# A change to a kernel

A Trainium2 kernel in Tile. Each change is traced through the code before it is run; then its result is given, and at the end why.

## The inputs

From the reference program:

~~~python
D_MODEL = 1024
BATCH = 1
SEQ = 512
DEPTH = 2
DEC_BATCH = 1
DEC_SEQ = 32
PAST_LEN = 1024
CHUNK = 64
Q_BLOCK = 128
MLA_HEADS = 8
MLA_NOPE = 64
MLA_ROPE = 32
MLA_V = 64
MLA_Q_RANK = 256
MLA_KV_RANK = 128
ROPE_BASE = 10000.0
SB_HEADS = 8
SB_DIM = 64
DIFF_HEADS = 4
DIFF_DIM = 64
BRANCH_W = 512
N_BRANCH = 3
D_FF = 2816
CONV_W = 3
EPS = 1e-6
MLA_SCALE = (MLA_NOPE + MLA_ROPE) ** -0.5
SB_SCALE = SB_DIM ** -0.5
DIFF_SCALE = DIFF_DIM ** -0.5
SPLITS = (MLA_Q_RANK, MLA_KV_RANK, MLA_ROPE,
          SB_HEADS * SB_DIM, SB_HEADS * SB_DIM, SB_HEADS * SB_DIM,
          2 * DIFF_HEADS * DIFF_DIM, 2 * DIFF_HEADS * DIFF_DIM, 2 * DIFF_HEADS * DIFF_DIM,
          N_BRANCH * D_MODEL)
N_IN = sum(SPLITS)
SPLIT_IDX = tuple(int(i) for i in np.cumsum(SPLITS)[:-1])
kernel_name = 'hybrid_mla_stickbreak_diffattn_convffn_stream_step'
~~~

The reference program's inputs, by name, type and shape:

~~~text
x_prompt: float32 [1, 512, 1024]
x_sample: float32 [1, 32, 1024]
cache_mla_ckv: float32 [2, 1, 1024, 128]
cache_mla_krope: float32 [2, 1, 1024, 32]
cache_sb_k: float32 [2, 1, 1024, 8, 64]
cache_sb_v: float32 [2, 1, 1024, 8, 64]
cache_diff_k: float32 [2, 1, 1024, 4, 2, 64]
cache_diff_v: float32 [2, 1, 1024, 4, 128]
state_ffn_conv: float32 [2, 1, 2, 2816]
mix_norm_g: float32 [2, 1024]
w_in: float32 [2, 1024, 6560]
mla_q_norm_g: float32 [2, 256]
mla_w_uq: float32 [2, 256, 768]
mla_kv_norm_g: float32 [2, 128]
mla_w_uk: float32 [2, 128, 512]
mla_w_uv: float32 [2, 128, 512]
mla_qn_g: float32 [2, 64]
mla_kn_g: float32 [2, 64]
mla_qr_g: float32 [2, 32]
mla_kr_g: float32 [2, 32]
diff_qn_g: float32 [2, 64]
diff_kn_g: float32 [2, 64]
diff_lambda: float32 [2, 4, 64]
diff_subln_g: float32 [2, 128]
w_br_mla: float32 [2, 512, 1024]
w_br_sb: float32 [2, 512, 1024]
w_br_diff: float32 [2, 512, 1024]
w_out: float32 [2, 1024, 1024]
ffn_norm_g: float32 [2, 1024]
ffn_w_up: float32 [2, 1024, 5632]
ffn_conv_w: float32 [2, 3, 2816]
ffn_conv_b: float32 [2, 2816]
ffn_w_down: float32 [2, 2816, 1024]
~~~

## The kernel

This version passes the check below. Parts that the changes do not touch are left out, as marked.

~~~python
import math
import numpy as np
import concourse.bacc as bacc
import concourse.bass as bass
import concourse.tile as tile
from concourse import mybir
from concourse.bass_utils import run_bass_kernel_spmd
F32 = mybir.dt.float32
F32R = mybir.dt.float32r
AF = mybir.ActivationFunctionType
ALU = mybir.AluOpType
AX = mybir.AxisListType
PSUM = bass.MemoryType.PSUM
# ... lines 14 to 16 left out
TS, TP, PAST = 32, 512, 1024
T = TS + TP
# ... lines 19 to 23 left out
PASSES = ((0, 0), (0, 1), (1, 0))
BR = ("sb", "df", "ml")
NEG = -1.0e30
# ... lines 27 to 34 stand in the diff
    return range(lo, lo + int(GATES[n]) if n < 12 else 24)
def plan():
    out = []
    for l in range(L):
# ... lines 39 to 43 left out
        for u in range(8):
            if u < 7:
                out += unit(*(("sb", u + 1) if u < 3 else ("df", u - 3)))
            else:
# ... lines 48 to 56 stand in the diff
        out += gates(12)
        for m in range(8):
# ... lines 59 to 77 left out
class Sched:
    def __init__(self):
        self.free = dict(pe=0.0, act=0.0, dve=0.0, pool=0.0, dma=0.0)
# ... lines 81 to 86 left out
        self.free[eng] = end
        f.ready = end + LAT
    def spawn(self, gen, ready=None, daemon=False):
        self.fibers.append(Fiber(gen, self.cur.ready if ready is None else ready, daemon))
# ... lines 91 to 96 left out
    def run(self):
        while not all(f.daemon for f in self.fibers + self.waiting):
# ... lines 99 to 121 left out
    def take(self, tag, n=1):
        q = self.tok[tag]
        while len(q) < n:
            yield WAIT
        q.sort()
        for _ in range(n):
            self.cur.ready = max(self.cur.ready, q.pop(0))
        yield
    def give(self, tag, n=1, extra=0.0):
        self.tok[tag] += [self.cur.ready + extra] * n
    def put(self, d, k, v=True):
        d[k] = (v, self.cur.ready)
    def need(self, d, *ks):
        for k in ks:
            while k not in d:
                yield WAIT
        for k in ks:
# ... lines 139 to 145 stand in the diff
        self.raw, self.parts = {}, {}
        self.s.spawn(self.loader(), daemon=True)
        self.s.spawn(self.splitter(), daemon=True)
    def loader(self):
        s, o = self.s, 0
        for key, n in self.plan:
# ... lines 152 to 159 left out
    def splitter(self):
        s, K = self.s, self.K
        for key, n in self.plan:
# ... lines 163 to 166 left out
            raw = self.raw.pop(key)[0]
# ... lines 168 to 173 left out
    def get(self, *key):
        yield from self.s.need(self.parts, key)
        return self.parts.pop(key)[0]
    def get_raw(self, *key):
        yield from self.s.need(self.raw, key)
        return self.raw.pop(key)[0]
# ... lines 180 to 187 stand in the diff
    def __init__(self, tc, a):
        self.tc, self.nc, self.a = tc, tc.nc, a
# ... lines 190 to 193 left out
    def t(self, pool, shape, tag, dt=F32):
        self.nid += 1
        return pool.tile(shape, dt, tag=tag, name=f"{tag}_{self.nid}", bufs=SLOTS[tag])
    def al(self, pool, shape, tag, dt=F32):
        yield from self.s.take(tag)
        return self.t(pool, shape, tag, dt)
    def tf(self):
        return (yield from self.al(self.P, [128, T], "tf"))
# ... lines 202 to 207 left out
    def act(self, out, in_, func, **kw):
        x = sum(1 for v in kw.values() if not isinstance(v, float))
        self.nc.scalar.activation(out=out, in_=in_, func=func, **kw)
        self.s.op("act", 0.833 * self.n(out) + 95 + 93 * x)
    def copy(self, out, in_):
        self.act(out, in_, AF.Copy)
    def tt(self, out, in0, in1, op):
        self.nc.vector.tensor_tensor(out=out, in0=in0, in1=in1, op=op)
        self.s.op("dve", 1.04 * self.n(out) + 65)
# ... lines 217 to 219 left out
    def stt(self, out, in0, scalar, in1, op0, op1):
        self.nc.vector.scalar_tensor_tensor(out=out, in0=in0, scalar=scalar, in1=in1, op0=op0, op1=op1)
        self.s.op("dve", 1.04 * self.n(out) + 65)
    def dcopy(self, out, in_):
        self.nc.vector.tensor_copy(out=out, in_=in_)
        self.s.op("dve", 0.8 * self.n(out) + 65)
    def dscale(self, out, in_, s1, op=ALU.mult, s2=None, op1=None):
        kw = dict(op1=op1) if op1 is not None else {}
        self.nc.vector.tensor_scalar(out=out, in0=in_, scalar1=s1, scalar2=s2, op0=op, **kw)
        self.s.op("dve", 0.52 * self.n(out) + 65)
# ... lines 230 to 232 left out
    def red(self, out, in_, op, negate=False):
        self.nc.vector.tensor_reduce(out=out, in_=in_, op=op, axis=AX.X, negate=negate)
        self.s.op("dve", 1.04 * self.n(in_) + 65)
    def recip(self, out, in_):
        self.nc.vector.reciprocal(out=out, in_=in_)
        self.s.op("dve", 8 * self.n(out) + 65)
    def ttr(self, out, in0, in1, acc):
        self.nc.vector.tensor_tensor_reduce(out=out, in0=in0, in1=in1, op0=ALU.add, op1=ALU.min, scale=-1.0,
                                            scalar=3e38, accum_out=acc)
        self.s.op("dve", 1.04 * self.n(out) + 65)
# ... lines 243 to 249 left out
    def rnd(self, out, src, eng="act"):
# ... lines 251 to 256 left out
    def split(self, x2, src, hi="act"):
        self.rnd(x2[:, 0], src, hi)
        yield
        self.tt(x2[:, 1], src, x2[:, 0].bitcast(F32), ALU.subtract)
        yield
    def mm(self, out, lhsT, rhs, start, stop, chk=True):
        self.nc.tensor.matmul(out=out, lhsT=lhsT, rhs=rhs, start=start, stop=stop, skip_group_check=not chk)
        self.s.op("pe", max(self.n(out) / 2.4 + 2.5, self.n(lhsT) / 1.2))
        self.s.cur.ready -= LAT
# ... lines 266 to 270 left out
    def pe_done(self):
        self.s.cur.ready += LAT + 60
# ... lines 273 to 275 left out
    def z(self, n=1):
        yield from self.s.take("z", n)
        r = [self.t(self.ps, [128, 512], "z") for _ in range(n)]
        return r[0] if n == 1 else r
    def pv(self):
        return (yield from self.al(self.ps, [128, 512], "pv"))
    def gain(self, c, n=1):
        return self.gp[:, c:c + n]
    def cst(self, i):
        return self.cr[:, i * 128:(i + 1) * 128]
    def store(self, out, src):
        self.nc.sync.dma_start(out=out, in_=src)
    def gemm(self, post, KT, lhs, rhs, n=T, chunk=None, wait=None, free=None, both=False):
        hn, tag, s = n // 2, self.gtag, self.s
        box, ws = {}, {}
        def bank(h):
            box["g", h] = yield from self.al(self.ps, [128, 512], tag)
        def part(h, k, seen):
# ... lines 294 to 297 left out
            if wait and not seen:
                yield from wait(k)
# ... lines 300 to 328 left out
    def half(self, box, h, n=T):
# ... lines 330 to 339 left out
    def launch(self, gens, width):
        live = [0]
        def one(g):
            yield from g
            live[0] -= 1
        for g in gens:
            while live[0] >= width:
                yield WAIT
            live[0] += 1
            self.s.spawn(one(g))
            yield
# ... lines 351 to 391 left out
    def group_ms(self, out, c, s2s, n, scale=1.0):
# ... lines 393 to 404 left out
    def proj(self, key, R, post, lasth=False, both=False):
# ... lines 406 to 409 left out
        def wait(k):
# ... lines 411 to 413 left out
        def free(k):
# ... lines 415 to 418 left out
        return lambda: self.gemm(post, 8, lambda w, k, a: w[:, a, k], lambda k, b: R["h", k][0][:, b], T, chunk, wait,
                                 free, both)
    def evac(self, box, R, tag="tf"):
# ... lines 422 to 430 left out
    def evac_copy(self, box, z, n=T):
        for h in range(2):
            g, c = yield from self.half(box, h, n)
            self.copy(z[:, c], g)
            self.unbank(box, h)
            yield
    def group_norm(self, z, c, gcol, n=T):
        sq = (yield from self.tf())[:, :n]
        self.act(sq, z, AF.Square)
        yield
        s2 = (yield from self.al(self.P, [128, 2, T], "tr", F32R))[:, :, :n]
        yield from self.split(s2, sq, "pool")
        yield from self.group_ms(sq, c, [s2], n)
# ... lines 444 to 450 stand in the diff
        u = yield from self.al(self.A, [128, 2, T], "u", F32R)
        yield from self.split(u, z, hi)
        self.s.put(dst, name, u)
    def v_tr(self, dst, z, heads):
        vst = yield from self.al(self.A, [128, 1024], "vst", F32R)
        vn = yield from self.al(self.A, [32, 2, 128], "vn", F32R)
# ... lines 457 to 463 left out
        src = g.rearrange("p (j d) -> p j d", d=d)
# ... lines 465 to 510 left out
        def past():
            self.s.spawn(self.past(dst, "kp", ("kp" + b, l, u)))
            self.s.spawn(self.past(dst, "vp", ("vp" + b, l, u)))
            yield
# ... lines 515 to 517 left out
    def past(self, dst, name, key):
        t = (yield from self.al(self.A, [128, 2176], "pk", F32R))[:, :2048].rearrange("p (s c) -> p s c", s=2)
        raw = yield from self.ws.get_raw(*key)
        for a in (0, 512):
            yield from self.split(t[:, :, a:a + 512], raw[:, a:a + 512])
        self.s.give("ws")
        self.s.put(dst, name, t)
# ... lines 525 to 535 left out
        keys = [(m, b) for m in range(8) for b in range(3)]
# ... lines 537 to 582 left out
    def load_o(self):
        def one(i):
# ... lines 585 to 588 left out
            if i < 2:
                o = yield from self.al(self.P, [128, 2, T], "tr", F32R)
            else:
                o = yield from self.al(self.F, [128, 2, T], "act", F32R)
            yield from self.split(o, t)
            self.s.give("tf")
            self.s.put(self.o, i, o)
        self.s.spawn(self.launch((one(i) for i in range(12)), 4))
    def aw(self, tag, p=128, dt=F32):
# ... lines 598 to 603 stand in the diff
        yield
        for h in range(2):
            r = slice(64 * h, 64 * h + 64)
            self.copy(t[r, :, 32 * h:32 * h + 32], q[r, :, :TS].bitcast(F32))
# ... lines 608 to 612 left out
        self.act(t, t, AF.Exp, scale=-1.0)
        yield
        self.act(t, t, AF.Ln, bias=1.0)
# ... lines 616 to 618 left out
    def sb_sample(self, d, U):
        yield from self.s.need(d, "q", "k", "kp", "vn", "vp")
        k, kp, vp, vn = d["k"][0], d["kp"][0], d["vp"][0], d["vn"][0]
# ... lines 622 to 624 left out
        for kt in range(8):
            for i, (x, y) in enumerate(PASSES):
                self.mm(zp[:, 64 * kt:64 * kt + 64], kp[:, x, 128 * kt:128 * kt + 128], qb[:, y],
                        kt == 0 and i == 0, False, False)
        for i, (x, y) in enumerate(PASSES):
            self.mm(zn, k[:, x, :TS], qb[:, y], i == 0, False, False)
        self.s.give("qbd")
        self.pe_done()
        yield
        t = (yield from self.aw("wp"))[:, :512]
        tn = (yield from self.aw("wp"))[:32, :64]
        yield from self.softplus(zn, tn)
        tn3 = tn.rearrange("p (h q) -> p h q", h=2)
        self.sel(tn3, [[0, 2], [1, 32]], -1)
        yield
        yield from self.softplus(zp, t)
        R = yield from self.aw("w1")
# ... lines 642 to 644 left out
        for kt in range(6, -1, -1):
            o = 64 * kt
            self.ptt(R[:, o:o + 64], R[:, o + 64:o + 128], t[:, o + 64:o + 128], ALU.add)
        yield
        s2 = yield from self.aw("w2")
        yield from self.split(s2[:, :, :512], t)
        n2 = yield from self.al(self.A, [32, 2, 64], "n2", F32R)
        yield from self.split(n2, tn)
        self.s.give("wp", 2)
        for x in range(2):
            self.mm(zp, self.cst(C_TRI), s2[:, x, :512], False, False, False)
        for x in range(2):
            self.mm(zn, self.cst(C_TRI)[:32, :32], n2[:, x], False, x == 1, False)
        self.s.give("n2")
        self.s.give("w2")
        self.pe_done()
        yield
        an = yield from self.al(self.A, [32, 64], "an")
# ... lines 663 to 707 left out
        oa = U["oa"]
# ... lines 709 to 713 left out
    def sb_chain(self, d, U, h, j):
        r = slice(64 * h, 64 * h + 64)
        N = TP - 128 * j
# ... lines 717 to 719 left out
        z = (yield from self.z())[:, :N]
        for i, (x, y) in enumerate(PASSES):
            self.mm(z, k[r, x, c0:c0 + 128], q[r, y, c0:T], i == 0, False, False)
        self.pe_done()
        yield
        t = (yield from self.aw("wp"))[:, :N]
        yield from self.softplus(z, t)
        self.sel(t[:, :128], [[1, 128]], -1)
        yield
# ... lines 729 to 735 stand in the diff
        else:
            sp = (yield from self.aw("w2"))[:, :, :N]
        yield from self.split(sp, t)
        self.s.give("wp")
        self.s.put(U, ("sp", h, j), sp)
        for x in range(2):
            self.mm(z, self.cst(C_TRI), sp[:, x], False, j == 3 and x == 1, False)
        self.pe_done()
        yield
        if j < 3:
            yield from self.s.need(U, *[("sp", h, jj) for jj in range(j + 1, 4)])
# ... lines 747 to 791 left out
    def sb_unit(self, l, u, d):
        U = {}
# ... lines 794 to 805 left out
                yield self.sb_chain(d, U, h, j)
# ... lines 807 to 813 stand in the diff
        yield from self.s.need(d, "q", "k", "kp", "vn", "vp")
        k, kp, vp, vn = d["k"][0], d["kp"][0], d["vp"][0], d["vn"][0]
        qb = yield from self.qbd(d["q"][0])
        E = al[:64, 512:512 + 1056]
        nm = (yield from self.al(self.A, [128, 8], "nm"))[:64]
        pcs = ((0, 512), (512, 512), (1024, 32))
        zs = yield from self.z(3)
# ... lines 821 to 833 left out
        self.act(E, E, AF.Exp, scale=-1.0, bias=nm[:, 3:4], accum_out=nm[:, 4:5])
# ... lines 835 to 860 left out
        p2 = yield from self.aw("w2")
# ... lines 862 to 888 left out
    def df_score(self, d, U, P, i):
        N = 128 * (i + 1)
        yield from self.s.need(d, "q", "k")
        yield from self.s.need(U, "al")
        q, k, al = d["q"][0], d["k"][0], U["al"][0]
        nm = yield from self.al(self.A, [128, 8], "nm")
        ss = [(yield from self.aw("wp"))[:, :N]]
        zs = [z[:, :N] for z in (yield from self.z(2))]
        ss.append((yield from self.aw("w1"))[:, :N])
        for m in range(2):
            r = slice(64 * m, 64 * m + 64)
            for n, (x, y) in enumerate(PASSES):
                self.mm(zs[m], q[r, x, TS + 128 * i:TS + 128 * i + 128], k[r, y, TS:TS + N], n == 0, n == 2)
        self.pe_done()
# ... lines 903 to 918 left out
    def pt_chain(self, P, j, U, key, vp, fin):
        N = TP - 128 * j
# ... lines 921 to 933 left out
        p2 = yield from self.aw("w2")
# ... lines 935 to 938 left out
        for k, (lhsT, x) in enumerate(vp()):
            self.mm(pv[:, 128 * j:], lhsT, p2[:, x, :N], j == 0 and k == 0, U["n", key] == 4 and k == len(vp()) - 1, False)
        self.s.give("w2")
        self.s.put(U, ("pvd", key, j))
        yield
        if U["n", key] == 4:
            U["n", key] = 0
            self.pe_done()
            self.s.give("wp", 4)
            yield from fin(pv)
    def df_unit(self, l, u, d, M):
        U, P = {}, {}
        def vp(j):
# ... lines 952 to 958 left out
        def last():
# ... lines 960 to 965 left out
            oa = U["oa"]
            sq = yield from self.aw("w1")
            self.act(sq, oa, AF.Square)
            yield
            s2 = yield from self.aw("w2")
# ... lines 971 to 999 left out
    def lat_tasks(self, l, R, M):
# ... lines 1001 to 1055 left out
        def kr(box):
            z = yield from self.evac(box, R, "wk")
            tkr = yield from self.tf()
            self.nc.sync.dma_start(out=tkr, in_=self.a["tkr"])
            yield from self.group_norm(z, C_KR, G_KR)
            self.tt(z, z, tkr, ALU.mult)
            self.s.give("tf")
            yield
            hv = (yield from self.al(self.A, [128, T], "wk"))[:64]
            self.copy(hv, z[64:128])
            yield
            self.tt(hv, z[:64], hv, ALU.add)
            self.s.give("wk")
            yield
            self.store(self.a["kr"][l], hv[:32])
            self.s.spawn(krparts(hv))
        def krparts(hv):
            po = yield from self.al(self.A, [128, 2, T], "u", F32R)
# ... lines 1074 to 1079 left out
            self.s.put(M, "po", po)
        def tabs():
            def go():
# ... lines 1083 to 1105 stand in the diff
            yield
        return [go], [go2]
    def ml_prep(self, l, u, M, d):
        def q_task(h):
            def chunk(k):
# ... lines 1111 to 1116 left out
            def free(k):
# ... lines 1118 to 1121 left out
            def post(box):
# ... lines 1123 to 1131 left out
                self.s.spawn(fin(z))
            def fin(z):
                yield from self.to_u(d, ("qe", "qo")[h], z)
                self.s.give("wk")
# ... lines 1136 to 1172 stand in the diff
            if u == 3:
                self.s.give("ckv")
            yield
            def post():
                vst = yield from self.al(self.A, [128, 1024], "vst", F32R)
                vv = vst.rearrange("p (j s d) -> p j s d", s=2, d=64)
                src = g.rearrange("p (j d) -> p j d", d=64)
                self.copy(vv[:, :, 0], src)
                yield
                self.tt(vv[:, :, 1], src, vv[:, :, 0].bitcast(F32), ALU.subtract)
                self.s.give("g")
# ... lines 1184 to 1240 stand in the diff
        N = 128 * (i + 1)
        nm = yield from self.al(self.A, [128, 8], "nm")
        p = (yield from self.aw("wp"))[:, :N]
        z = (yield from self.z())[:, :N]
        for n, (x, y) in enumerate(PASSES):
            self.mm(z, q[:, x, TS + 128 * i:TS + 128 * i + 128], k[:, y, TS:TS + N], n == 0, False, False)
        self.mm(z[:, N - 64:], self.cst(C_P64)[:1], self.cst(C_MASK)[:1, :64], False, True, False)
        self.pe_done()
# ... lines 1249 to 1252 left out
        self.act(p, z, AF.Exp, bias=nm[:, 0:1], accum_out=nm[:, 1:2])
        self.s.give("z")
        yield
        self.recip(nm[:, 2:3], nm[:, 1:2])
        yield
        self.pscale(p, p, nm[:, 2:3])
# ... lines 1259 to 1271 stand in the diff
        for b in range(3):
            z = yield from self.z()
            nk = 4 if b < 2 else 1
            rows = 128 if b < 2 else 32
# ... lines 1276 to 1280 left out
            p2 = (yield from self.aw("w2"))[:rows, :, :128 * nk]
            yield from self.split(p2, z[:rows, :128 * nk])
            self.s.give("z")
            for k in range(nk):
                kt = 4 * b + k
                for i, (x, y) in enumerate(PASSES):
                    lhsT = M["cn"][0][:, x] if b == 2 else M["ckN"][0][:, x, 128 * kt:128 * kt + 128]
                    self.mm(pv[:, :128], lhsT, p2[:, y, 128 * k:128 * k + 128], b == 0 and k == 0 and i == 0, b == 2 and i == 2)
            self.s.give("w2")
# ... lines 1290 to 1312 stand in the diff
            self.s.give("vn")
    def ml_unit(self, l, u, M, d, UU):
        U = UU[u]
# ... lines 1316 to 1319 left out
        def vneed(g):
            yield from self.s.need(d, "v")
# ... lines 1322 to 1328 stand in the diff
                self.s.put(U, ("o", h))
# ... lines 1330 to 1348 stand in the diff
                yield self.ml_score(M, d, h, PP[h], U, i)
# ... lines 1350 to 1356 stand in the diff
        def loads():
            for m in range(8):
# ... lines 1359 to 1362 left out
        def mk(m):
            def chunk(k):
# ... lines 1365 to 1369 left out
            def free(k):
# ... lines 1371 to 1374 left out
            def post(box):
# ... lines 1376 to 1434 left out
    def down_tasks(self, l, hf, acts, X, fin):
        def mk(m):
            def chunk(k):
# ... lines 1438 to 1440 left out
            def free(k):
# ... lines 1442 to 1445 left out
            def post(box):
# ... lines 1447 to 1458 left out
    def run(self):
        tc, nc, a, s = self.tc, self.nc, self.a, self.s
        with tc.tile_pool(name="P", bufs=1) as P, tc.tile_pool(name="ps", bufs=1, space=PSUM) as ps, \
                tc.tile_pool(name="dr", bufs=1, space=DRAM) as dr:
# ... lines 1463 to 1469 stand in the diff
            self.nlam = P.tile([128, 1], F32, tag="nlam", name="nlam")
            lw = P.tile([128, 8], F32, tag="lw", name="lw")
            self.conv = P.tile([128, 4 * NI], F32, tag="conv", name="conv")
# ... lines 1473 to 1475 left out
            od = dr.tile([12, 128, T], F32, tag="od", name="od")
# ... lines 1477 to 1479 left out
            def xload(m):
# ... lines 1481 to 1484 left out
                yield from self.norm_tile(m, x, G_MIX, 0, R)
                s.give("tf")
# ... lines 1487 to 1499 stand in the diff
                nc.scalar.preload_act_table_set("natural_log_exp_and_others")
                self.gp = self.gpl[l]
                if l == 0:
                    s.spawn(self.launch([consts()] + [xload(m) for m in range(8)], 4))
# ... lines 1504 to 1516 left out
                sg = self.gain(G_SUB)
                nc.vector.tensor_scalar(out=sg, in0=sg, scalar1=1.0 - lam_init, scalar2=None, op0=ALU.mult)
                dq = self.gain(G_DQ)
# ... lines 1520 to 1525 stand in the diff
                self.m2 = {}
                with tc.tile_pool(name="F", bufs=1) as F:
# ... lines 1528 to 1553 left out
    def attention(self, l, R):
        s = self.s
        with self.tc.tile_pool(name="A", bufs=1) as A:
            self.A = A
            M = {}
# ... lines 1559 to 1595 left out
def _pack(inp):
    w_in = inp["w_in"]
    offs = np.cumsum([0, 256, 128, 32, 512, 512, 512, 512, 512, 512, 3072])
    cq, ckv, kr, sq, sk, sv, dq, dk, dv, gt = [int(o) for o in offs[:-1]]
# ... lines 1600 to 1602 left out
    def one(key):
# ... lines 1604 to 1628 left out
        if n == "ckT":
            return inp["cache_mla_ckv"][l, 0].T
        if n == "ckN":
            return _kt(inp["cache_mla_ckv"][l, 0])
        if n == "krp":
# ... lines 1634 to 1640 stand in the diff
            for h in range(2):
                c = inp["mla_w_uq"][l][:, 96 * (2 * u + h):96 * (2 * u + h) + 96]
                no, ro = c[:, :64], c[:, 64:]
                parts.append(_kt(np.concatenate([no, ro, _swap(ro, 32)] if h == 0 else [ro, _swap(ro, 32), no], axis=1)))
# ... lines 1645 to 1652 left out
        if n == "dn":
            _, _, m, hf, c = key
            k0 = 11 * hf + (0, 6)[c]
            k1 = 11 * hf + (6, 11)[c]
# ... lines 1657 to 1659 left out
    for key, n in plan():
# ... lines 1661 to 1665 left out
    for l in range(L):
# ... lines 1667 to 1671 left out
        qr = inp["mla_qr_g"][l]
# ... lines 1673 to 1676 left out
        g[:, G_KN] = np.tile(inp["mla_kn_g"][l], 2)
# ... lines 1678 to 1683 left out
        g[:, G_CB:G_CB + NI] = inp["ffn_conv_b"][l].reshape(NI, 128).T
        g[:, G_ST:G_ST + 2 * NI] = inp["state_ffn_conv"][l, 0].T.reshape(NI, 128, 2).transpose(1, 0, 2).reshape(128, -1)
    x = np.concatenate([inp["x_sample"][0], inp["x_prompt"][0]], axis=0).T.reshape(8, 128, T)
# ... lines 1687 to 1693 stand in the diff
    c[C_P64] = (i[:, None] // 64 == i[None, :] // 64) / 64.0
    e = np.where(i < 64, 0, np.where(i < 96, 1, 2))
    c[C_ME] = (e[:, None] == e[None, :]) * np.where(i < 64, 1 / 64, 1 / 32)[None, :]
    o = np.where(i >= 64, 0, np.where(i < 32, 1, 2))
    c[C_MO] = (o[:, None] == o[None, :]) * np.where(i >= 64, 1 / 64, 1 / 32)[None, :]
# ... lines 1699 to 1704 stand in the diff
    cos, sin = np.cos(ang).astype(np.float32), np.sin(ang).astype(np.float32)
    C, S = np.concatenate([cos, cos]), np.concatenate([-sin, sin])
    tkr = np.concatenate([C, C, S, S])
    tq = np.concatenate([C, S, C, S])
    sl = (2.0 ** (-8.0 * np.arange(1, 5) / 4)).astype(np.float32)
    p = np.arange(128)[:, None]
    cc = np.arange(512)[None, :] - 384
    alp = -sl[:, None, None] * np.abs(p - cc).astype(np.float32)
# ... lines 1713 to 1719 stand in the diff
def _unpack(r):
    y = r["y"].reshape(D, T).T
    def rows(x, shape):
# ... lines 1723 to 1725 left out
    ckv, kr = rows(r["ckv"], (128,)), rows(r["kr"], (32,))
# ... lines 1727 to 1735 left out
def kernel(**inputs):
    inp = {k: np.asarray(v) for k, v in inputs.items()}
# ... lines 1738 to 1749 left out
~~~

## The check

Each version is built for the chip and then run in the instruction-level simulator with its race detector on. The run must end, and the outputs must be finite and agree with the reference within bounds. A version can fail by a data race, a semaphore race, a deadlock, NaN or inf, wrong values, a read of memory that it has not written, or a refusal by the build. The simulator fills memory that was never written with NaN and refuses most reads of bytes that still belong to an earlier tile. Tile gives a tile its slot at its first write; tiles of one tag take their slots in the order in which the code first writes them, while other ready work may be reordered; a deadlock over slots is found when the kernel is built.

## Change 1, to the kernel above

~~~diff
--- before.py
+++ after.py
@@ -27,8 +27,8 @@
 G_MIX, G_FFN, G_CQ, G_CKV, G_QE, G_QO, G_KN, G_KR, G_DQ, G_DK, G_SUB = 0, 8, 16, 18, 19, 20, 21, 22, 23, 24, 25
 G_CW, G_CB, G_ST = 26, 26 + 3 * NI, 26 + 4 * NI
 G_N = 26 + 6 * NI
-C_TRI, C_NEG1, C_P64, C_ME, C_MO, C_I128, C_KR, C_MASK = range(8)
-C_N = 8
+C_TRI, C_NEG1, C_P64, C_ME, C_MO, C_I128, C_KR, C_MASK, C_QB = range(9)
+C_W = 9 * 128 + 64
 GATES = "222222222220"
 def gate_ids(n):
     lo = sum(int(c) for c in GATES[:n])
@@ -48,9 +48,11 @@
                 out += [((n, l), 1024) for n in ("cq0", "cq1", "ckv", "kr")]
             out += gates(u)
         for u in range(4):
-            out += [(("uq", l, u), 512), (("ukv", l, u), 256), (("ckT", l, u), 1024)]
+            out += [(("uq", l, u), 512)]
+            if u % 2 == 0:
+                out += [(("ukv", l, u), 768)]
             if u == 0:
-                out += [(("krp", l), 1024)]
+                out += [(("ckT", l), 1024), (("krp", l), 1024)]
             out += gates(8 + u)
             if u == 0:
                 out += [(("ckN", l), 1024)]
@@ -139,7 +141,7 @@
             self.cur.ready = max(self.cur.ready, d[k][1])
         yield
 class Stream:
-    RAW = ("kpsb", "vpsb", "kpdf", "vpdf", "ckN", "krp", "ukv")
+    RAW = ("kpsb", "vpsb", "kpdf", "vpdf", "ckN", "ckT", "krp", "ukv")
     def __init__(self, K, ap, pool):
         self.K, self.nc, self.s, self.ap, self.pool = K, K.nc, K.s, ap, pool
         self.plan = plan()
@@ -180,8 +182,8 @@
 SLOTS = dict(
     g=2, z=4, pv=2,
     ws=3, wx=2, h=8, tf=5, tr=2, rstd=1, post=3,
-    u=4, vst=2, vn=2, pk=2, b8=2, wp=4, w1=3, w2=2, wk=5, oa=2, qbd=2, n2=1, an=1, os=1, nm=8,
-    ckv=1, uk=2, uv=3, tq=1, E=1, Ke=1, Ko=1,
+    u=4, vst=2, vn=2, pk=2, b8=2, wp=4, w1=3, w2=2, wk=3, oa=2, qbd=2, n2=1, an=1, os=1, nm=8,
+    ckv=1, uk=1, uv=2, qp=1, qr=1, tq=1, E=1, Ke=1, Ko=1,
     x=8, ap=2, cc=2, act=18, sgl=4,
 )
 class Kern:
@@ -444,7 +446,10 @@
         self.s.give("tr")
         self.act(sq, sq, AF.Exp, scale=-0.5)
         yield
-        self.stt(z, z, self.gain(gcol), sq, ALU.mult, ALU.mult)
+        if gcol is None:
+            self.tt(z, z, sq, ALU.mult)
+        else:
+            self.stt(z, z, self.gain(gcol), sq, ALU.mult, ALU.mult)
         self.s.give("tf")
         yield
     def to_u(self, dst, name, z, hi="act"):
@@ -598,6 +603,9 @@
         if tag == "w2":
             return (yield from self.al(self.A, [128, 2, T], "w2", F32R))
         return (yield from self.al(self.A, [p, T], tag, dt))
+    def b8(self):
+        t = yield from self.al(self.A, [128, 2112], "b8", F32R)
+        return t.rearrange("p (s c) -> p s c", s=2)
     def qbd(self, q):
         t = yield from self.al(self.A, [128, 2, 64], "qbd", F32R)
         self.pset(t.bitcast(F32), 0.0)
@@ -729,7 +737,7 @@
         off = {3: 0, 2: 128, 1: 384}
         if j:
             if j == 3:
-                U["sp", h] = yield from self.al(self.A, [128, 2, 1024], "b8", F32R)
+                U["sp", h] = (yield from self.b8())[:, :, :1024]
             while ("sp", h) not in U:
                 yield WAIT
             sp = U["sp", h][:, :, off[j]:off[j] + N]
@@ -807,7 +815,7 @@
         self.s.spawn(last())
     def df_sample(self, u, d, U):
         U["oa"] = yield from self.al(self.A, [128, T], "oa")
-        al = yield from self.al(self.A, [128, 2048], "b8")
+        al = yield from self.al(self.A, [128, 2112], "b8")
         self.nc.sync.dma_start(out=al[:, :512], in_=self.a["alp"][u])
         self.nc.sync.dma_start(out=al[:64, 512:512 + 1056], in_=self.a["als"][u])
         self.s.put(U, "al", al)
@@ -1083,23 +1091,23 @@
                 t = yield from self.al(self.A, [128, T], "tq")
                 self.nc.sync.dma_start(out=t, in_=self.a["tq"])
                 self.s.put(M, "tq", t)
-                M["E"] = self.t(self.A, [128, 1056], "E")
             self.s.spawn(go())
             yield
         return [self.proj((n, l), R, f) for n, f in (("cq0", cq0), ("cq1", cq1), ("ckv", ckv), ("kr", kr))] + [tabs]
     def ml_past(self, l, M):
-        def kr():
+        def past(name, key, rows, new):
             yield from self.s.need(M, "b8")
-            ke = yield from self.al(self.A, [128, 2, 1024], "b8", F32R)
-            ko = yield from self.al(self.A, [128, 2, 1024], "b8", F32R)
-            raw = yield from self.ws.get_raw("krp", l)
-            yield from self.split(ke[64:128], raw[64:128])
-            yield from self.split(ko[:64], raw[:64])
+            t = yield from self.b8()
+            raw = yield from self.ws.get_raw(key, l)
+            yield from self.split(t[:rows, :, :1024], raw[:rows])
             self.s.give("ws")
-            self.s.put(M, "ke", ke)
-            self.s.put(M, "ko", ko)
+            yield from self.s.need(M, new)
+            self.dcopy(t[:rows, :, 1024:], M[new][0][:rows, :, :TS].bitcast(F32))
+            yield
+            self.s.put(M, name, t)
         def go():
-            self.s.spawn(kr())
+            self.s.spawn(past("ckt", "ckT", 128, "ckv"))
+            self.s.spawn(past("krt", "krp", 64, "po"))
             yield
         def go2():
             self.s.spawn(self.past(M, "ckN", ("ckN", l)))
@@ -1136,37 +1144,32 @@
             return lambda: self.gemm(post, 2, lambda w, k, a: w[:, a, h, k], lambda k, b: M["cq"][0][:, k, b], T, chunk,
                                      None, free)
         def ukv():
-            uk = yield from self.al(self.A, [128, 2, 128], "uk", F32R)
-            uv = yield from self.al(self.A, [128, 2, 128], "uv", F32R)
             raw = yield from self.ws.get_raw("ukv", l, u)
-            yield from self.split(uk, raw[:, :128])
-            yield from self.split(uv, raw[:, 128:256])
+            uk = yield from self.al(self.A, [128, 2, 512], "uk", F32R)
+            yield from self.split(uk, raw[:, :512])
+            self.s.put(M, ("uk", u // 2), uk)
+            uv = yield from self.al(self.A, [128, 2, 256], "uv", F32R)
+            yield from self.split(uv, raw[:, 512:768])
             self.s.give("ws")
-            self.s.put(d, "uk", uk)
-            self.s.put(M, ("uv", u), uv)
+            self.s.put(M, ("uv", u // 2), uv)
         def sp():
             self.s.spawn(ukv())
             yield
-        def k_task(out, n, src, need, chunk=None, free=None):
+        o = 128 * (u % 2)
+        def k_task():
             def wait(k):
-                yield from self.s.need(d, "uk")
-                if need:
-                    yield from self.s.need(M, need)
+                yield from self.s.need(M, ("uk", u // 2), "ckv")
             def post(box):
-                z = (yield from self.al(self.A, [128, T], "wk"))[:, :n]
-                yield from self.evac_copy(box, z, n)
-                yield from self.group_norm(z, C_P64, G_KN, n)
-                self.s.put(d, out, z)
-            return lambda: self.gemm(post, 1, lambda w, k, a: d["uk"][0][:, a], lambda k, b: src(b), n, chunk, wait, free)
-        def ck(k):
-            d["ckT"] = yield from self.ws.get("ckT", l, u)
-        def ckfree(k):
-            self.s.give("wx")
-            self.s.give("uk")
+                z = yield from self.al(self.A, [128, T], "wk")
+                yield from self.evac_copy(box, z)
+                yield from self.group_norm(z, C_P64, None)
+                self.s.spawn(self.ml_keys(M, d, z))
+            yield from self.gemm(post, 1, lambda w, k, a: M["uk", u // 2][0][:, a, o:o + 128], lambda k, b: M["ckv"][0][:, b],
+                                 T, None, wait)
         def v_task():
-            yield from self.s.need(M, ("uv", u), "ckv")
+            yield from self.s.need(M, ("uv", u // 2), "ckv")
             g = yield from self.al(self.ps, [128, 512], "g")
-            uv, c = M["uv", u][0], M["ckv"][0]
+            uv, c = M["uv", u // 2][0][:, :, o:o + 128], M["ckv"][0]
             for j in range(4):
                 for i, (x, y) in enumerate(PASSES):
                     self.mm(g[:, 128 * j:128 * j + 128], c[:, x, TS + 128 * j:TS + 128 * j + 128], uv[:, y], i == 0, i == 2)
@@ -1184,57 +1187,79 @@
                 yield
                 self.s.put(d, "v", vst)
             self.s.spawn(post(), self.s.free["pe"] + LAT + 60)
-        def keys():
-            self.s.spawn(self.ml_keys(M, d, u))
-            yield
-        return [sp, q_task(0), q_task(1), k_task("kn", T, lambda b: M["ckv"][0][:, b], "ckv"), v_task,
-                k_task("k0", 512, lambda b: d["ckT"][:, b, :512], None, ck),
-                k_task("k1", 512, lambda b: d["ckT"][:, b, 512:], None, None, ckfree), keys]
-    def ml_keys(self, M, d, u):
-        yield from self.s.need(M, "ke", "ko", "pe", "po")
-        yield from self.s.need(d, "k0", "k1", "kn")
-        pcs = (("k0", 0, 512, "k"), ("k1", 512, 512, "k"), ("kn", 0, T, "p"))
+        return ([sp] if u % 2 == 0 else []) + [q_task(0), q_task(1), k_task, v_task]
+    def ml_keys(self, M, d, z):
+        yield from self.s.need(M, "pe", "po")
         for h, e in enumerate("eo"):
             yield from self.s.take("K" + e)
             r = slice(64 * h, 64 * h + 64)
-            for nm, c, n, t in pcs:
-                yield from self.split(M[t + e][0][r, :, c:c + n], d[nm][0][r], ("act", "pool")[h])
+            yield from self.split(M["p" + e][0][r], z[r], ("act", "pool")[h])
             self.s.put(d, ("K", h))
-        self.s.give("wk", 3)
-    def ml_sample(self, M, d, u, h):
-        yield from self.s.need(d, ("qe", "qo")[h], ("K", h))
-        q = d[("qe", "qo")[h]][0]
-        kp, kn = M[("ke", "ko")[h]][0], M[("pe", "po")[h]][0]
-        g4 = 2 * (u % 2) + h
-        if g4 == 0:
-            yield from self.s.take("E")
-            yield from self.s.need(M, "tq")
-            M["l", u // 2] = yield from self.al(self.A, [128, 8], "nm")
-        r = slice(32 * g4, 32 * g4 + 32)
-        while ("l", u // 2) not in M:
+        self.s.give("wk")
+    def ml_rms(self, M, p):
+        E = M["E", p] = yield from self.al(self.A, [128, 1056], "E")
+        yield from self.s.need(M, ("uk", p), "ckt")
+        uk, ct = M["uk", p][0], M["ckt"][0]
+        left = [5]
+        def piece(c, n):
+            sq = (yield from self.tf())[:, :2 * n]
+            g = (yield from self.z())[:, :2 * n]
+            for s in range(2):
+                for i, (x, y) in enumerate(PASSES):
+                    self.mm(g[:, s * n:s * n + n], uk[:, x, 128 * s:128 * s + 128], ct[:, y, c:c + n], i == 0, i == 2)
+            self.pe_done()
+            yield
+            self.act(sq, g, AF.Square)
+            self.s.give("z")
+            yield
+            s2 = (yield from self.al(self.P, [128, 2, T], "tr", F32R))[:, :, :2 * n]
+            yield from self.split(s2, sq, "pool")
+            self.s.give("tf")
+            z = (yield from self.z())[:, :n]
+            for s in range(2):
+                for b in range(2):
+                    self.mm(z, self.cr[:, 128 * C_QB + 64 - 64 * s:128 * C_QB + 192 - 64 * s],
+                            s2[:, b, s * n:s * n + n], s == 0 and b == 0, s == 1 and b == 1)
+            self.s.give("tr")
+            self.pe_done()
+            yield
+            self.act(E[:, c:c + n], z, AF.Ln, bias=self.eps)
+            self.s.give("z")
+            left[0] -= 1
+            if not left[0]:
+                yield
+                self.act(E, E, AF.Exp, scale=-0.5)
+                self.s.put(M, ("r", p))
+        yield from self.launch([piece(256 * i, 256 if i < 4 else 32) for i in range(5)], 2)
+    def ml_q(self, M, d, u):
+        p = u // 2
+        if u % 2 == 0:
+            M["qp", p] = yield from self.al(self.A, [128, 2, 128], "qp", F32R)
+            M["qr", p] = yield from self.al(self.A, [64, 2, 128], "qr", F32R)
+        yield from self.s.need(d, "qe", "qo")
+        yield from self.s.need(M, ("uk", p))
+        while ("qr", p) not in M:
             yield WAIT
-        lt = M["l", u // 2]
-        E = M["E"][r]
-        nm = (yield from self.al(self.A, [128, 8], "nm"))[:32]
-        pcs = ((0, 512), (512, 512), (1024, 32))
-        zs = [z[:32, :n] for z, (_, n) in zip((yield from self.z(3)), pcs)]
-        for (c, n), z in zip(pcs, zs):
+        uk, qp, qr = M["uk", p][0], M["qp", p], M["qr", p]
+        o = 64 * (u % 2)
+        z = (yield from self.z())[:, :64]
+        for h in range(2):
+            q = d[("qe", "qo")[h]][0]
+            r = slice(64 * h, 64 * h + 64)
             for i, (x, y) in enumerate(PASSES):
-                rhs = kn[:, y, :TS] if c == 1024 else kp[:, y, c:c + 512]
-                self.mm(z, q[:, x, :TS], rhs, i == 0, i == 2)
+                self.mm(z[:, 32 * h:32 * h + 32], uk[r, x, 256 + 2 * o:384 + 2 * o], q[r, y, :TS], i == 0, i == 2)
         self.pe_done()
         yield
-        for i in range(3):
-            self.red(nm[:, i:i + 1], zs[i], ALU.max, True)
-            yield
-        self.red(nm[:, 3:4], nm[:, :3], ALU.min)
-        yield
-        for i, (c, n) in enumerate(pcs):
-            self.act(E[:, c:c + n], zs[i], AF.Exp, bias=nm[:, 3:4], accum_out=lt[r, i:i + 1])
-            self.s.give("z")
-            yield
-        self.s.give("nm")
-        self.s.put(M, ("s", u, h))
+        for h in range(2):
+            q = d[("qe", "qo")[h]][0]
+            self.dcopy(qr[:, :, o + 32 * h:o + 32 * h + 32], q[64 - 64 * h:128 - 64 * h, :, :TS].bitcast(F32))
+            yield
+        yield from self.split(qp[:, :, o:o + 64], z)
+        self.s.give("z")
+        self.s.put(M, ("q", u))
+        if u % 2:
+            yield from self.s.need(M, ("r", p))
+            self.s.give("uk")
     def ml_score(self, M, d, h, P, U, i):
         yield from self.s.need(d, ("qe", "qo")[h], ("K", h))
         q, k = d[("qe", "qo")[h]][0], M[("pe", "po")[h]][0]
@@ -1259,13 +1284,40 @@
         self.s.give("nm")
         yield
         self.s.put(P, i, p)
-    def ml_group(self, M, u, UU):
-        yield from self.s.need(M, *[("s", u - 1 + s, h) for s in range(2) for h in range(2)])
-        yield from self.s.need(M, "ckN", "cn")
-        E, lt = M["E"], M["l", u // 2]
-        self.red(lt[:, 3:4], lt[:, :3], ALU.add)
-        self.recip(lt[:, 4:5], lt[:, 3:4])
-        self.dscale(E, E, lt[:, 4:5])
+    def ml_group(self, M, u):
+        yield from self.s.need(M, ("q", u - 1), ("q", u), ("r", u // 2), "ckt", "krt", "ckN", "cn")
+        p = u // 2
+        E = M["E", p]
+        qp, qr, ct, kr = M["qp", p], M["qr", p], M["ckt"][0], M["krt"][0]
+        nm = yield from self.al(self.A, [128, 8], "nm")
+        for j, (c, n) in enumerate(((0, 512), (512, 512), (1024, 32))):
+            e = E[:, c:c + n]
+            z = (yield from self.z())[:, :n]
+            for i, (x, y) in enumerate(PASSES):
+                self.mm(z, qp[:, x], ct[:, y, c:c + n], i == 0, i == 2)
+            self.pe_done()
+            yield
+            self.tt(e, z, e, ALU.mult)
+            self.s.give("z")
+            yield
+            z = (yield from self.z())[:, :n]
+            for i, (x, y) in enumerate(PASSES):
+                self.mm(z, qr[:, x], kr[:64, y, c:c + n], i == 0, i == 2)
+            self.pe_done()
+            yield
+            self.ttr(e, z, e, nm[:, j:j + 1])
+            self.s.give("z")
+            yield
+        self.s.give("qp")
+        self.s.give("qr")
+        if u == 3:
+            self.s.give("b8", 2)
+        self.red(nm[:, 3:4], nm[:, :3], ALU.min)
+        yield
+        self.act(E, E, AF.Exp, scale=-1.0, bias=nm[:, 3:4], accum_out=nm[:, 4:5])
+        yield
+        self.recip(nm[:, 5:6], nm[:, 4:5])
+        self.dscale(E, E, nm[:, 5:6])
         self.s.give("nm")
         yield
         pv = yield from self.pv()
@@ -1290,23 +1342,24 @@
             yield
         self.s.give("E")
         self.pe_done()
+        so = yield from self.al(self.A, [128, 64], "an")
         us = yield from self.aw("w2")
         yield from self.split(us[:, :, :128], pv[:, :128])
         self.s.give("pv")
         for s in range(2):
-            p = u - 1 + s
             z = yield from self.z()
             for i, (x, y) in enumerate(PASSES):
-                self.mm(z[:, :64], M["uv", p][0][:, x], us[:, y, 64 * s:64 * s + 64], i == 0, i == 2)
+                self.mm(z[:, :64], M["uv", p][0][:, x, 128 * s:128 * s + 128], us[:, y, 64 * s:64 * s + 64], i == 0, i == 2)
             self.pe_done()
             yield
             for h in range(2):
                 r = slice(64 * h, 64 * h + 64)
-                self.dcopy(UU[s]["oa"][r, :TS], z[r, 32 * h:32 * h + 32])
+                self.dcopy(so[r, 32 * s:32 * s + 32], z[r, 32 * h:32 * h + 32])
             self.s.give("z")
-            self.s.put(UU[s], "s")
-            self.s.give("uv")
-            yield
+            yield
+            self.store(self.od[8 + u - 1 + s][:, :TS], so[:, 32 * s:32 * s + 32])
+        self.s.give("an", 1, 2000.0)
+        self.s.give("uv")
         self.s.give("w2")
         if u == 3:
             self.s.give("pk")
@@ -1322,7 +1375,6 @@
             yield from g
         def first():
             U["oa"] = yield from self.al(self.A, [128, T], "oa")
-            yield from self.ml_sample(M, d, u, 0)
         def fin(h):
             def f(pv):
                 yield from self.fold(pv, U["oa"], h)
@@ -1330,19 +1382,20 @@
             return f
         def kfree(h):
             yield from self.s.need(U, *[("sc", h, i) for i in range(4)])
-            yield from self.s.need(M, ("s", u, h))
+            yield from self.s.need(M, ("q", u))
             self.s.give("u")
             self.s.give("K" + "eo"[h])
             if u == 3:
                 self.s.give("u")
-                self.s.give("b8")
         def last():
-            yield from self.s.need(U, ("o", 0), ("o", 1), "s")
+            yield from self.s.need(U, ("o", 0), ("o", 1))
             self.s.give("vst")
-            self.store(self.od[8 + u], U["oa"])
+            self.store(self.od[8 + u][:, TS:], U["oa"][:, TS:])
             self.s.give("oa", 1, 2000.0)
         yield first()
-        yield self.ml_sample(M, d, u, 1)
+        if u % 2 == 0:
+            yield self.ml_rms(M, u // 2)
+        yield self.ml_q(M, d, u)
         for h in range(2):
             self.s.spawn(kfree(h))
             for i in range(4):
@@ -1350,7 +1403,7 @@
             for j in range(4):
                 yield vneed(self.pt_chain(PP[h], j, U, h, lambda h=h, j=j: vp(h, j), fin(h)))
         if u % 2:
-            yield self.ml_group(M, u, [UU[u - 1], U])
+            yield self.ml_group(M, u)
         self.s.spawn(last())
     def out_tasks(self, l, xsrc, X, R):
         xl = {}
@@ -1463,7 +1516,7 @@
             self.P, self.ps, self.gtag = P, ps, "g"
             self.gpl = [P.tile([128, G_N], F32, tag=f"gp{l}", name=f"gp{l}") for l in range(L)]
             self.ident = P.tile([128, 128], F32, tag="ident", name="ident")
-            self.cr = P.tile([128, C_N * 128], F32R, tag="cr", name="cr")
+            self.cr = P.tile([128, C_W], F32R, tag="cr", name="cr")
             self.eps = P.tile([128, 1], F32, tag="eps", name="eps")
             nc.vector.memset(self.eps, EPS)
             self.lamv = P.tile([128, 1], F32, tag="lamv", name="lamv")
@@ -1487,13 +1540,13 @@
             def consts():
                 nc.sync.dma_start(out=self.ident, in_=a["ident"])
                 nc.sync.dma_start(out=self.gpl[1], in_=a["gains"][1])
-                for i in range(0, C_N, 4):
-                    n = 128 * min(4, C_N - i)
+                for i in range(0, C_W, 512):
+                    n = min(512, C_W - i)
                     raw = yield from self.tf()
-                    nc.sync.dma_start(out=raw[:, :n], in_=a["cst"][:, 128 * i:128 * i + n])
+                    nc.sync.dma_start(out=raw[:, :n], in_=a["cst"][:, i:i + n])
                     s.cur.ready += 2000.0
                     yield
-                    self.copy(self.cr[:, 128 * i:128 * i + n], raw[:, :n])
+                    self.copy(self.cr[:, i:i + n], raw[:, :n])
                     s.give("tf")
                     yield
             for l in range(L):
@@ -1520,6 +1573,9 @@
                 nc.vector.tensor_scalar(out=dq, in0=dq, scalar1=0.125, scalar2=None, op0=ALU.mult)
                 mq = self.gain(G_QE, 2)
                 nc.vector.tensor_scalar(out=mq, in0=mq, scalar1=MLA_SCALE, scalar2=None, op0=ALU.mult)
+                for h in range(2):
+                    r = slice(64 * h, 64 * h + 64)
+                    nc.vector.tensor_tensor(out=mq[r, h:h + 1], in0=mq[r, h:h + 1], in1=self.gain(G_KN)[r], op=ALU.mult)
                 self.gtag = "g"
                 self.attention(l, R)
                 R2, X, acts = {}, {}, {}
@@ -1634,7 +1690,8 @@
             return np.tile(inp["cache_mla_krope"][l, 0].T, (4, 1))
         if n == "ukv":
             o = 128 * key[2]
-            return np.concatenate([inp["mla_w_uk"][l][:, o:o + 128], inp["mla_w_uv"][l][:, o:o + 128]], axis=1)
+            uk, uv = inp["mla_w_uk"][l], inp["mla_w_uv"][l]
+            return np.concatenate([uk[:, o:o + 256], uk[:, o:o + 128].T, uk[:, o + 128:o + 256].T, uv[:, o:o + 256]], axis=1)
         if n == "uq":
             u = key[2]
             parts = []
@@ -1687,7 +1744,7 @@
     lam = np.ascontiguousarray(np.broadcast_to(inp["diff_lambda"].reshape(L, 1, 256), (L, 128, 256)))
     return dict(wts=wts, gains=gains, x=x, lam=lam)
 def _consts():
-    c = np.zeros((C_N, 128, 128), np.float32)
+    c = np.zeros((10, 128, 128), np.float32)
     i = np.arange(128)
     c[C_TRI] = -(i[:, None] >= i[None, :]).astype(np.float32)
     c[C_NEG1] = -1.0
@@ -1699,6 +1756,7 @@
     c[C_I128] = 1.0 / 128
     c[C_KR] = (i[:, None] // 32 == i[None, :] // 32) / 32.0
     c[C_MASK] = NEG
+    c[C_QB, :, 64:] = (i[:, None] // 64 == i[None, :64] // 32) / 64.0
     pos = np.concatenate([PAST + np.arange(TS), np.arange(TP)]).astype(np.float32)
     inv = (np.float32(10000.0) ** (-np.arange(16, dtype=np.float32) / np.float32(16))).astype(np.float32)
     ang = (pos[None, :] * inv[:, None]).astype(np.float32)
@@ -1713,7 +1771,7 @@
     alp = np.where((p < 64) & (cc >= 64), np.float32(NEG), alp).astype(np.float32)
     q = np.arange(64)[:, None] % 32
     als = -sl[:, None, None] * np.abs(PAST + q - np.arange(1056)[None, :]).astype(np.float32)
-    return dict(cst=np.ascontiguousarray(c.transpose(1, 0, 2)).reshape(128, -1), ident=np.eye(128, dtype=np.float32), tkr=tkr.astype(np.float32),
+    return dict(cst=np.ascontiguousarray(c.transpose(1, 0, 2).reshape(128, -1)[:, :C_W]), ident=np.eye(128, dtype=np.float32), tkr=tkr.astype(np.float32),
                 tq=tq.astype(np.float32), alp=alp, als=als.astype(np.float32))
 _OUTS = dict(y=(8, 128, T), ckv=(L, 128, T), kr=(L, 32, T), sbk=(L, 4, 128, T), sbv=(L, 4, 128, T),
              dk=(L, 4, 128, T), dv=(L, 4, 128, T), convo=(L, 128, 4 * NI))
~~~

### Trace

1. Hunks in order.
- Constants: `C_QB` is block 8, and `C_W` = 9*128+64 = 1216 columns.
- Plan: `ukv` becomes one 768-column chunk per pair; `ckT` comes once per layer and joins `RAW`.
- `SLOTS`: wk 5 to 3, uk 1, uv 2, new qp and qr.
- `group_norm` accepts no gain.
- `b8()` gives [128,2,1056] tiles; the `sb_chain` and `df_sample` users of tag b8 grow to 2112 columns.
- `tabs` no longer makes E.
- `ml_past` makes `ckt` and `krt`.
- `ukv`, `k_task` and `v_task` index pair tiles; `keys` goes, and `ml_keys` handles only new keys.
- `ml_sample` is replaced by `ml_rms` and `ml_q`; `ml_group` computes scores for four heads.
- Sample outputs go through `so` (tag an) to `od[..][:, :TS]`.
- The `G_KN` gain is folded into the q gains; `consts` and `_pack` follow.

2. Is the new constant right? `c[C_QB, :, 64:]` fills columns 64 to 127 of block 8 with (row//64 == col//32)/64. For s=0 the lhsT slice starts at 1024+64, so columns 1088 to 1215: pattern, then 64 zeros of block 9. Output rows 0 to 63 get heads 0 and 1. For s=1 it is 1024 to 1151: zeros, then pattern, so rows 64 to 127. The last column is 1215, inside `C_W`. `consts` copies 512, 512 and 192 columns, so all are written. Rows 32*g4 agree with the query layout below.

3. Are the packed weights indexed properly? At u=2, `o` = 256 in `_pack`, so uk columns 256 to 511 are heads 4 to 7. Widths are 256+128+128+256 = 768. `uk` takes `raw[:, :512]`, `uv` takes `raw[:, 512:768]`. `ml_q` reads `256 + 2 * o` with o = 0 or 64, hence 256 or 384: the two transposed blocks, whose rows are two heads of 64. Right.

4. Does the folded gain reach both key paths? `mq[r, h:h+1]` multiplies rows 0 to 63 of column QE and rows 64 to 127 of QO, the nope rows. New keys pass `group_norm(z, C_P64, None)`, and past keys use only the reciprocal RMS in E. The algebra q·uk^T·c·rms stands.

5. `ml_rms`: pieces at 0, 256, 512, 768 with n=256, and at 1024 with n=32. The first `g` is 512 fp32 wide, 2 KiB, one bank. Each s group finishes before the next start. Both have full K=128. The five Ln writes cover 1056 columns, and the last fiber through `left` issues Exp over E. Every column is written first.

6. `krt` and `ckt`: `t[:rows, :, :1024]` is split, then `t[:rows, :, 1024:]` gets 32 columns of `po` or `ckv`. `krt` has only rows 0 to 63, and `ml_group` reads `kr[:64]`. `qr` takes q rows 64 to 127 for h=0 and 0 to 63 for h=1, the rope halves. Shapes [64,2,32] agree. The operands are SBUF on VectorE, one input, legal.

7. `ml_group`: `self.tt(e, z, e, ALU.mult)` has one PSUM input; `ttr` writes -(z+e) with minimum in `nm[:, j]`, and the reduction gives minus the maximum. `Exp` with scale -1 and that bias is exp(score - max). Values close.

8. Release of `uk`: one slot. `ml_q` at u=1 gives it after its matmuls and after `("r", p)`. The remaining reader is `k_task` of unit 1, while the next writer is `sp` of unit 2, listed after it. The task runner is among the left-out lines; the list order favours safety. `b8` is given twice at u=3, matching its two takes.

9. `wk` at three: `ml_prep` of one unit takes q0, q1 and k, three; q tiles wait for `u` tokens that `kfree` of the previous unit gives, and that unit already has its keys. During `kr`, z plus `hv` are two. A starved `hv` would need unit 1's q to overtake it; the fiber scheduler's choice is left out, so this remains a small doubt.

10. `od`: the sample store no longer holds `last()` back. Is `od` read before the `ml_group` store? `load_o` allocates from `self.F`, a pool opened after `self.attention(l, R)`, so the stores precede it in the code.

11. Now the matmuls of `ml_q`, run by hand. One bank is taken: `z = (yield from self.z())[:, :64]`. For h=0, three matmuls use `uk[r, x, ...]` and `q[r, y, :TS]` with r = 0:64, writing z columns 0 to 31 on 128 partitions. For h=1, r = 64:128, writing columns 32 to 63 of the same bank and partitions. Nothing stands between h=0's third matmul and h=1's first: `self.pe_done()` comes after the loop and only moves a modelled time.

12. Does queue order cover this? K is 64 in both, starting at partitions 0 and 64, so they occupy different row tiles. The Trainium skill's tensor engine page says the row position comes from the operands' start partitions and that matmuls in distinct row groups run concurrently. Its PSUM page says different row tiles cannot access the same PSUM bank at one time, that software must synchronise them, and that two such writes into one bank and quadrant raise a collision. Disjoint columns give no relief. Tile leaves two TensorE instructions to queue order only, and names row tiles as the exception.

13. Do the printed neighbours share this shape? `sb_sample` uses `qbd`, a block-diagonal query, so its contraction spans all 128 rows; `df_score` uses 64-row slices but gives each m its own bank `zs[m]`; `sb_chain` keeps one r per bank. `ml_score` follows K=128 with K=1 at row 0, which overlaps the full array's rows. `ml_q` alone puts two disjoint row tiles into one bank back to back. It occurs for every u, so on every schedule.

14. In `ml_group`, the K=128 `qp` product and the K=64 `qr` product have separate z tiles, so the fault is not repeated there.

15. Weighing: values, sources and releases close on the printed lines, save the doubt over `wk` and the unseen task runner. The unordered pair in `ml_q` is present on every schedule and met at the first ML unit. The forecast is a PSUM bank conflict between the h=0 and h=1 matmuls into `z`. The remaining uncertainty is whether the race detector judges by bank and row tile or only by overlapping bytes.

Verdict before the run: it fails with a data race (chance of passing: 36 in 100).

### Result

The version failed with a data race.

~~~text
PsumBankConflict: PSUM bank conflict (core 0): PE WRITE(z_860_5733) and the earlier PE WRITE(z_860_5733) both use PSUM bank 4, partitions 0-31, and nothing orders them: the earlier instruction is PE instruction #3262 and engine PE is only synchronized with PE instructions through #3225. PSUM collision: two Tensor Engine matmuls from different row tiles (stationary operands at SBUF partitions 0 and 64, tiling mode 64x128) write the same PSUM bank quadrant (partitions 0-127 and 0-127) without ordering. The PE array runs different row tiles of one tiling mode concurrently; on trn2 this is NRT error 1004 (PSUM_COLLISION) at 4 or more fp32 columns per matmul and silently wrong sums at 1-2 columns.
Prior Instruction I-5736 :  PE Matmult out=[dt.float32@z_860_5733_set:[[512, 128], [1, 32]]] in=[dt.float32r@u_849_5663_set:[[1088, 64], [1, 32]], dt.float32r@uk_812_5506_set+768:[[1024, 64], [1, 128]]] start_tensor_calc=False stop_tensor_calc=True tile_size=(64, 128) tile_position=(0, 0) 
Current Instruction I-5737 :  PE Matmult wait:S[Activation_49]>=594 out=[dt.float32@z_860_5733_set+32:[[512, 128], [1, 32]]] in=[dt.float32r@u_855_5689_set+69632:[[1088, 64], [1, 32]], dt.float32r@uk_812_5506_set+65792:[[1024, 64], [1, 128]]] start_tensor_calc=True stop_tensor_calc=False tile_size=(64, 128) tile_position=(64, 0) 
~~~

## Trying a fix

Steps 11 and 12 found this. I-5736 is the last head-0 pass in `ml_q` (`uk` +768, stationary partition 0). I-5737 is the first head-1 pass (`uk` +65792 = 64*1024 + 256, partition 64). Both write z_860_5733 in bank 4. Each head needs its own bank.

~~~diff
--- before.py
+++ after.py
@@ -1243,10 +1243,10 @@
         uk, qp, qr = M["uk", p][0], M["qp", p], M["qr", p]
         o = 64 * (u % 2)
-        z = (yield from self.z())[:, :64]
+        zs = [z[:, :32] for z in (yield from self.z(2))]
         for h in range(2):
             q = d[("qe", "qo")[h]][0]
             r = slice(64 * h, 64 * h + 64)
             for i, (x, y) in enumerate(PASSES):
-                self.mm(z[:, 32 * h:32 * h + 32], uk[r, x, 256 + 2 * o:384 + 2 * o], q[r, y, :TS], i == 0, i == 2)
+                self.mm(zs[h], uk[r, x, 256 + 2 * o:384 + 2 * o], q[r, y, :TS], i == 0, i == 2)
         self.pe_done()
         yield
@@ -1255,6 +1255,7 @@
             self.dcopy(qr[:, :, o + 32 * h:o + 32 * h + 32], q[64 - 64 * h:128 - 64 * h, :, :TS].bitcast(F32))
             yield
-        yield from self.split(qp[:, :, o:o + 64], z)
-        self.s.give("z")
+        for h in range(2):
+            yield from self.split(qp[:, :, o + 32 * h:o + 32 * h + 32], zs[h])
+            self.s.give("z")
         self.s.put(M, ("q", u))
         if u % 2:
~~~

The two row tiles now write different live PSUM tiles, so they never share a bank, as in `df_score`. The two splits fill the same 64 columns of `qp` before `("q", u)` is put. `z(2)` takes both tokens together out of four, and both are given back. The changed fiber schedule could expose a slot deadlock over `wk` or `uk`, and wrong values may have been hidden by the first fault; the printed lines show neither. Chance of passing: 84 in 100.

The patched version passed the check.

The run confirms that a bank for each head ends the conflict and that values agree; the patched version was not run on a chip. The patch cures the fault and adds no order between the two heads' matmuls. "Each head needs its own bank" was stricter than the rule: one bank would also do if the first matmul of head 1 waited for the last of head 0 to complete. It gives up one more of the four `z` slots for the length of the exchange and cuts one split into two. All parts of the change stay. The printed lines show no other place to mend.

## Why change 1 failed

The deciding rule is in the message and in the Trainium skill's PSUM page: different row tiles may not write one bank at the same time, and software must order them. Before the change, `ml_sample` contracted all 128 rows of `q[:, x, :TS]`, and each piece had its own `z` tile. A chip would be harmed too: that page measured error 1004 from 4 columns per matmul, and these write 32.

The trace in hindsight. The forecast was right. Steps 11 and 12 decided it.

Step 10 is false in "`load_o` allocates from `self.F`". For `i < 2` it takes `tr` from `self.P`; only later tiles use `self.F`. If tile `i` is loaded from `od[i]`, the sample rows at `od[8 + ...]` belong to the latter, but the load itself and where it is issued are left out, so the closing stays partly a guess.

Steps 8 and 9 leaned on the unseen task runner and scheduler. The patched version keeps the change's `SLOTS` line, with `wk=3` and `uk=1`, and passed, so their doubts did not come true in it. Step 15's doubt, whether the checker judges by row tile, is settled: it does. Step 13's "alone" covers printed matmuls only.

To carry over. When a change adds matmuls of one tiling mode whose operands lie on disjoint row tiles, such as partitions 0 to 63 and 64 to 127, check that they write different PSUM banks or quadrants, or that the later one waits for the earlier one to complete; disjoint columns and queue order do not keep two such row tiles apart.
